# A change to a kernel

A Trainium2 kernel in raw Bass. Each change is traced through the code before it is run; then its result is given, and at the end why.

## The inputs

From the reference program:

~~~python
D_MODEL = 1024
BATCH = 1
SEQ = 512
DEPTH = 1
DEC_BATCH = 1
DEC_SEQ = 32
PAST_LEN = 256
CHUNK = 64
RET_HEADS = 4
RET_HEAD_DIM = 128
RET_WIDTH = RET_HEADS * RET_HEAD_DIM
CONV_WIDTH = D_MODEL - RET_WIDTH
MIX_WIDTH = RET_WIDTH + CONV_WIDTH
IN_WIDTH = 4 * RET_WIDTH + 2 * CONV_WIDTH
CONV_KERNEL = 31
ROPE_BASE = 10000.0
PEER_HEADS = 8
PEER_KEYS = 128
PEER_EXPERTS = PEER_KEYS * PEER_KEYS
PEER_TOPK = 16
PEER_KEY_DIM = 128
PEER_BLOCK = 256
EPS = 1e-6
kernel_name = 'retention_conformer_peer_stream'
_drawn_inputs = setup_inputs
def setup_inputs(seed: int = 0) -> dict:
    key = jax.random.key(seed)
    ks = jax.random.split(key, 20)
    f32 = jnp.float32
    nrm = lambda k, shape, scale: scale * jax.random.normal(k, shape, f32)
    return {
        'x_prompt': nrm(ks[0], (BATCH, SEQ, D_MODEL), 1.0),
        'x_sample': nrm(ks[1], (DEC_BATCH, DEC_SEQ, D_MODEL), 1.0),
        'state_retention': nrm(ks[2], (DEPTH, DEC_BATCH, RET_HEADS, RET_HEAD_DIM, RET_HEAD_DIM), 1.0),
        'state_conv': nrm(ks[3], (DEPTH, DEC_BATCH, CONV_KERNEL - 1, CONV_WIDTH), 0.5),
        'norm_mix': 1.0 + nrm(ks[4], (DEPTH, D_MODEL), 0.02),
        'w_in': nrm(ks[5], (DEPTH, D_MODEL, IN_WIDTH), D_MODEL ** -0.5),
        'ret_gn_gain': 1.0 + nrm(ks[6], (DEPTH, RET_WIDTH), 0.02),
        'conv_dw': nrm(ks[7], (DEPTH, CONV_KERNEL, CONV_WIDTH), CONV_KERNEL ** -0.5),
        'conv_dw_bias': nrm(ks[8], (DEPTH, CONV_WIDTH), 0.02),
        'conv_ln_gain': 1.0 + nrm(ks[9], (DEPTH, CONV_WIDTH), 0.02),
        'conv_ln_bias': nrm(ks[10], (DEPTH, CONV_WIDTH), 0.02),
        'w_out': nrm(ks[11], (DEPTH, MIX_WIDTH, D_MODEL), MIX_WIDTH ** -0.5),
        'norm_ffn': 1.0 + nrm(ks[12], (DEPTH, D_MODEL), 0.02),
        'peer_query': nrm(ks[13], (DEPTH, D_MODEL, PEER_HEADS * 2 * PEER_KEY_DIM), D_MODEL ** -0.5),
        'peer_sub_keys': nrm(ks[14], (DEPTH, PEER_HEADS, 2, PEER_KEYS, PEER_KEY_DIM), PEER_KEY_DIM ** -0.5),
        'peer_down': nrm(ks[15], (DEPTH, PEER_EXPERTS, D_MODEL), D_MODEL ** -0.5),
        'peer_up': nrm(ks[16], (DEPTH, PEER_EXPERTS, D_MODEL), PEER_HEADS ** -0.5),
        'norm_final': 1.0 + nrm(ks[17], (D_MODEL,), 0.02),
    }
def setup_inputs(seed=0):
    import zlib
    import numpy as np
    out = dict(_drawn_inputs(seed))
    spreads = {}
    factors = {'ret_gn_gain': 39.269,
     'conv_ln_gain': 35.795,
     'conv_ln_bias': 33.03,
     'norm_final': 24.163,
     'norm_ffn': 17.891}
    for name, (base, spread) in spreads.items():
        noise = np.random.default_rng([zlib.crc32(name.encode()), seed]).standard_normal(out[name].shape)
        drawn = base * np.exp(spread * noise) if base else spread * noise
        out[name] = __import__('jax').numpy.asarray(drawn.astype(out[name].dtype))
    for name, factor in factors.items():
        out[name] = (out[name] * factor).astype(out[name].dtype)
    return out
~~~

## The kernel

This version passes the check below. Parts that the changes do not touch are left out, as marked.

~~~python
import math
from contextlib import ExitStack
import numpy as np
import concourse.bass as bass
from concourse import mybir
FP32 = mybir.dt.float32
U32 = mybir.dt.uint32
ALU = mybir.AluOpType
ACT = mybir.ActivationFunctionType
AX = mybir.AxisListType
P = 128
D = 1024
KD = D // P
SEQ, DEC = 512, 32
T = SEQ + DEC
TILES = SEQ // P + 1
ROWS = [P] * (SEQ // P) + [DEC]
SAMPLE = TILES - 1
PAST = 256
HEADS, HD = 4, 128
RW = HEADS * HD
CW = D - RW
CT = CW // P
TAPS = 31
PAD = TAPS - 1
SEC = 512
SECTIONS = (4 * RW + 2 * CW + D) // SEC
S_Q, S_K, S_V, S_G, S_A, S_B, S_OUT = 0, 1, 2, 3, 4, 5, 6
WEIGHT_ORDER = [S_A, S_B, S_Q, S_K, S_G, S_V, S_OUT, S_OUT + 1]
WSLOTS = 3
PH, KEYS, TOPK = 8, 128, 16
EXPERTS = KEYS * KEYS
FOLDED = P // DEC
HT = TILES - 1
VT = HT * PH + PH // FOLDED
HEAD_W = KD * 2 * KEYS
EPS = 1e-6
LOWEST = -3.0e38
SLOTS = 8
GROUP = 4
GROUPS = TOPK // GROUP
DIAGS = 8
BUFS = HT
PROJ = 6
def shape_constants():
# ... lines 46 to 51 left out
    for t in range(TILES):
        r = ROWS[t]
        trig[:r, t, 0] = np.cos(ang[t * P:t * P + r])
        trig[:r, t, 1] = np.sin(ang[t * P:t * P + r])
# ... lines 56 to 62 left out
    for h in range(HEADS):
# ... lines 64 to 66 left out
        key_decay[:DEC, 1, h] = np.exp(log_gamma[h] * (DEC - 1.0 - i[:DEC])) * scale
    ident = np.eye(P, dtype=f)
    fold = (np.arange(P)[:, None] % DEC == np.arange(P)[None, :]).astype(f)
    iota = np.broadcast_to(np.arange(TOPK, dtype=f), (P, TOPK))
    parts = [trig.reshape(P, -1), decay.reshape(P, -1), cross.reshape(P, -1), key_decay.reshape(P, -1),
             ident, fold, iota]
    return np.concatenate(parts, axis=1).astype(f)
C_TRIG = 0
C_DECAY = C_TRIG + TILES * HD
C_CROSS = C_DECAY + HEADS * P
C_KDEC = C_CROSS + HEADS * P
C_IDENT = C_KDEC + 2 * HEADS
C_FOLD = C_IDENT + P
C_IOTA = C_FOLD + P
C_WIDTH = C_IOTA + TOPK
G_MIX = 0
G_RET = G_MIX + KD
G_BIAS = G_RET + HEADS
G_LNG = G_BIAS + CT
G_LNB = G_LNG + CT
G_TAPS = G_LNB + CT
G_WIDTH = G_TAPS + CT * TAPS
def gammas(length):
    return [float(np.exp(np.log1p(-np.exp2(-5.0 - h)) * length)) for h in range(HEADS)]
def retention_schedule():
    def head(t):
        return [("ret_qT", t), ("ret_kT", t)] if t < TILES else []
    def out(t):
        return [("ret_out", t), ("ret_state", t)] if 0 <= t else []
    def scores(t):
        return [("ret_scores", t)] if t < TILES else []
    def back(t):
        return [("ret_yT", t)] if 0 <= t else []
    v = [[("qkvg", S_V, t)] for t in range(TILES)]
    order = v[0] + [("ln_mean", 0), ("ln_mean", 1)] + head(0) + v[1] + [("ln_var", 0), ("ln_var", 1)] + scores(0) + v[2]
    for t in range(1, TILES + 1):
        order += head(t) + out(t - 1) + scores(t) + back(t - 1)
        if t + 2 < TILES:
            order += v[t + 2]
    return order
def psum_jobs():
    jobs = [(("norm_t", t, i), "dve") for t in range(TILES) for i in range(2)]
    for s in (S_A, S_B):
        jobs += [(("glu", s, c), "act") for c in range(CT + 1)]
    for s in (S_Q, S_K, S_G):
        jobs += [(("qkvg", s, t), "act") for t in range(TILES)]
    jobs += [(name, "act" if name[0] == "qkvg" else "dve") for name in retention_schedule()]
    by = {"mix_out": "dve", "ffn_t": "act", "query": "act", "scores": "dve"}
    jobs += [(step, by[step[0]]) for step in TRANSITION if step[0] != "sum"]
    return jobs
def transition():
    def norm(t):
        return [("ffn_t", t, 0), ("ffn_t", t, 1), ("query", t)]
    mix = [("mix_out", t, i) for t in range(TILES) for i in range(2)]
    order = mix[0:3] + norm(0) + mix[3:4] + [("scores", 0)] + mix[4:5] + norm(1) + mix[5:6] + [("scores", 1)] + mix[6:]
    for t in range(2, TILES):
        order += [("sum", t - 2)] + norm(t) + [("scores", t)]
    return order + [("sum", GROUPS - 1)]
TRANSITION = transition()
JOBS = psum_jobs()
JOB = {name: n for n, (name, _) in enumerate(JOBS)}
EMPTIED = {}
_seen = {"dve": 0, "act": 0}
for _name, _by in JOBS:
    _seen[_by] += 1
    EMPTIED[_name] = _seen[_by]
BANKS = 7
FIRST_SUM = JOB[("mix_out", SAMPLE, 1)] + 1
Q_BANKS = 4
BANK = {name: n % BANKS if n < FIRST_SUM else Q_BANKS + (n - FIRST_SUM) % 3 for name, n in JOB.items()}
BEFORE = {}
_last = {}
for _name, _by in JOBS:
    if BANK[_name] in _last:
        BEFORE[_name] = _last[BANK[_name]]
    _last[BANK[_name]] = (_name, _by)
def build(nc, x_prompt, x_sample, state_ret, conv_state, weights, head_weights, params, consts, gain_ffn, gain_final,
          experts, y_prompt, y_sample, ret_prompt, ret_sample, conv_prompt, conv_sample):
    ctx = ExitStack()
    with ctx:
        def sb(name, shape, dt=FP32):
            return ctx.enter_context(nc.sbuf_tensor(name, shape, dt))
        def sem(name):
            return ctx.enter_context(nc.semaphore(name))
        z_at = WSLOTS * KD * SEC
        arena = sb("arena", [P, SLOTS * 2 * D + 2 * (HEAD_W + 2 * KEYS) + 2 * T + 2 * D])
        w_ring = arena[:, 0:z_at].rearrange("p (s k n) -> p s k n", s=WSLOTS, k=KD)
        z = arena[:, z_at:z_at + TILES * 4 * SEC].rearrange("p (t s n) -> p t s n", t=TILES, s=4)
        ring_rows = arena[:, 0:SLOTS * 2 * D].rearrange("p (s d) -> p s d", s=SLOTS)
        at = SLOTS * 2 * D
        head_w = []
        for i in range(2):
            head_w.append((arena[:, at:at + HEAD_W].rearrange("p (k n) -> p k n", k=KD),
                           arena[:, at + HEAD_W:at + HEAD_W + 2 * KEYS].rearrange("p (s n) -> p s n", s=2),
                           arena[:, at:at + HEAD_W + 2 * KEYS]))
            at += HEAD_W + 2 * KEYS
        queryT = arena[:, at:at + 2 * T].rearrange("p (s t) -> p s t", s=2)
        at += 2 * T
# ... lines 165 to 168 left out
        def scratch4(n):
            return scratch[:, n * RW:(n + 1) * RW].rearrange("p (h d) -> p h d", h=HEADS)
        q_rot, k_rot, k_dec, qT, kT, sc_dec, o_norm = (scratch4(n) for n in range(7))
        qT_cross = [scratch4(7), scratch4(8)]
# ... lines 173 to 180 left out
        row_gain = region_b[:, at:at + D]
        scores = region_b[:, at + D:at + D + HT * 2 * KEYS].rearrange("p (t s n) -> p t s n", t=HT, s=2)
        at += CT * (SEQ + PAD)
        u_s = region_b[:, at:at + CT * (DEC + PAD)].rearrange("p (c t) -> p c t", c=CT)
# ... lines 185 to 210 left out
        ident = cst[:, C_IDENT:C_FOLD]
# ... lines 212 to 232 left out
        ps = ctx.enter_context(nc.psum_tensor("ps", [P, 8, SEC], FP32))
        def bank(name):
            return ps[:, BANK[name], :]
        def rows_of(slot):
            return ring_rows[:, (slot + SLOTS // 2) % SLOTS]
# ... lines 238 to 284 left out
        def slot_filled(vt, k):
            return vt * (TOPK // SLOTS * 16) + 16 * (k // SLOTS + 1)
        block = ctx.enter_context(nc.Block())
        @block.sync
        def _(sp):
            sp.dma_start(xs[:, 0:SAMPLE, :], x_prompt.rearrange("(t p) d -> p t d", p=P)).then_inc(s_x, 16)
            sp.dma_start(xs[0:DEC, SAMPLE, :], x_sample).then_inc(s_x, 16)
            sp.dma_start(par[:, :], params).then_inc(s_par, 16)
            sp.dma_start(cst[:, :], consts).then_inc(s_cst, 16)
            for n, s in enumerate(WEIGHT_ORDER):
# ... lines 295 to 300 left out
                if WEIGHT_ORDER[n] == S_OUT + 1:
# ... lines 302 to 306 left out
                    sp.dma_start(row_gain, gain_ffn.to_broadcast([P, D])).then_inc(s_gain, 16)
            sp.wait_ge(s_by["dve"], EMPTIED[("ret_yT", SAMPLE)])
            sp.dma_start(head_w[0][2], head_weights[0]).then_inc(s_hw[0], 16)
            sp.dma_start(head_w[1][2], head_weights[1]).then_inc(s_hw[1], 16)
# ... lines 311 to 313 left out
            for j in range(1, FOLDED):
                sp.dma_start(hn[j * DEC:(j + 1) * DEC, SAMPLE, :], hn[0:DEC, SAMPLE, :]).then_inc(s_rep, 16)
            sp.dma_start(row_gain, gain_final.to_broadcast([P, D])).then_inc(s_gain2, 16)
            for head in range(2, PH):
                sp.wait_ge(s_proj, (head - 1) * PROJ)
                sp.dma_start(head_w[1][2], head_weights[head]).then_inc(s_hw[1], 16)
            for t in range(TILES):
                sp.wait_ge(s_yout, t + 1)
                out = y_prompt[t * P:(t + 1) * P, :] if t < SAMPLE else y_sample
                sp.dma_start(out, xs[0:ROWS[t], t, :]).then_inc(s_out, 16)
            sp.wait_ge(s_out, 16 * TILES)
            sp.wait_ge(s_convout, 32)
            sp.wait_ge(s_retout, 32)
        @block.gpsimd
        def _(pool):
            nc.gpsimd.memset(neg_half[:, :], -0.5)
            pool.drain()
            def inverse_root(out, in_, rows, n, ready):
                nc.gpsimd.tensor_scalar(out=out, in0=in_, scalar1=1.0 / n, scalar2=EPS, op0=ALU.mult, op1=ALU.add)
                pool.drain()
                width = out.shape[-1]
                power = neg_half[0:rows, 0:1]
                nc.gpsimd.tensor_tensor(out=out, in0=out, in1=power if width == 1 else power.to_broadcast([rows, width]),
                                        op=ALU.pow).then_inc(ready, 1)
# ... lines 338 to 342 left out
            def retention_root(t):
                pool.wait_ge(s_ostat, t + 1)
                inverse_root(ret_rstd[0:ROWS[t], :], mv[0:ROWS[t], :, 1], ROWS[t], 1, s_orstd)
            for t in range(TILES):
                r = ROWS[t]
                pool.wait_ge(s_by["act"], EMPTIED[("qkvg", S_K, t)])
                if t:
                    pool.wait_ge(s_pe, JOB[("ret_kT", t - 1)] + 1)
                cos = trig[0:r, t, 0].unsqueeze(1).to_broadcast([r, HEADS, half])
                sin = trig[0:r, t, 1].unsqueeze(1).to_broadcast([r, HEADS, half])
# ... lines 353 to 364 left out
                if t:
                    retention_root(t - 1)
                    pool.wait_ge(s_pe, JOB[("ret_state", t - 1)] + 1)
                kd = key_decay[0:r, 1 if t == SAMPLE else 0].unsqueeze(2).to_broadcast([r, HEADS, HD])
                nc.gpsimd.tensor_tensor(out=k_dec[0:r], in0=k_rot[0:r], in1=kd, op=ALU.mult).then_inc(s_kdec, 1)
            retention_root(SAMPLE)
            def mixed_root(t):
                pool.wait_ge(s_sq, TILES + t + 1)
                c = TILES + t
                inverse_root(rstd[0:ROWS[t], c:c + 1], sq_sum[0:ROWS[t], c:c + 1], ROWS[t], D, s_rstd)
            def gathers(vt, m, lo=0, hi=TOPK):
                if lo == 0:
                    pool.wait_ge(s_idx, vt + 1)
                    pool.nop(nofuse=True)
                for k in range(lo, hi):
                    if not (isinstance(vt, int) and vt == 0 and k < SLOTS):
                        pool.wait_ge(s_used, vt * TOPK + (k - SLOTS + 1))
                        pool.nop(nofuse=True)
                    pool.indirect_dma_start(rows_of(k % SLOTS), None, experts,
                                            bass.IndirectOffsetOnAxis(ap=expert[:, m, k:k + 1], axis=0))\
                        .then_inc(s_slot[k % SLOTS], 16)
            def final_root(t):
                pool.wait_ge(s_sq, 2 * TILES + t + 1)
                c = 2 * TILES + t
                inverse_root(rstd[0:ROWS[t], c:c + 1], sq_sum[0:ROWS[t], c:c + 1], ROWS[t], D, s_rstd)
            mixed_root(0)
            mixed_root(1)
# ... lines 392 to 395 left out
            gathers(0, 0, SLOTS // 2, TOPK)
            for m in range(1, HT):
                gathers(m, m)
            with pool.Fori(1, PH) as head:
                for m in range(HT):
                    gathers(head * HT + m, m)
            for vt in range(PH * HT, VT):
                gathers(vt, vt % BUFS)
            for t in range(TILES):
                final_root(t)
        @block.scalar
        def _(act):
            def square_sum(src, col, rows, junk):
                nc.scalar.activation(junk, src, ACT.Square, accum_out=sq_sum[0:rows, col:col + 1]).then_inc(s_sq, 1)
            def emptied(ins):
                ins.then_inc(s_by["act"], 1)
            def filled(name):
                act.wait_ge(s_pe, JOB[name] + 1)
            act.wait_ge(s_x, 32)
            for t in range(TILES):
                square_sum(xs[0:ROWS[t], t], t, ROWS[t], hn[0:ROWS[t], t])
            for s in (S_A, S_B):
                func, scale = (ACT.Copy, 0.5) if s == S_A else (ACT.Tanh, 0.5)
# ... lines 419 to 427 left out
            def rows_in(s, t):
                r = ROWS[t]
                filled(("qkvg", s, t))
                src = bank(("qkvg", s, t))[0:r]
                if s == S_G:
                    if t >= 2:
                        act.wait_ge(s_gate, t - 1)
                    nc.scalar.activation(gate_tanh[0:r, t % 2], src, ACT.Tanh, scale=0.5)
                    emptied(nc.scalar.activation(z[0:r, t, s], src, ACT.Copy, scale=0.5))
                else:
                    emptied(nc.scalar.activation(z[0:r, t, s], src, ACT.Copy))
            for s in (S_Q, S_K, S_G):
                for t in range(TILES):
                    rows_in(s, t)
            rows_in(S_V, 0)
            act.wait_ge(s_by["dve"], EMPTIED[("ln_mean", 1)])
            for c in range(CT):
                nc.scalar.activation(yT[:, HEADS + c, :], conv[:, c, :], ACT.Square).then_inc(s_csq, 1)
            rows_in(S_V, 1)
            act.wait_ge(s_by["dve"], EMPTIED[("ln_var", 1)])
            nc.scalar.activation(deviation, var[:, :], ACT.Sqrt).then_inc(s_dev, 1)
            rows_in(S_V, 2)
            act.wait_ge(s_yh, 1)
            for c in range(CT):
                nc.scalar.activation(yT[:, HEADS + c, :], conv[:, c, :], ACT.Tanh).then_inc(s_yt, 1)
            rows_in(S_V, 3)
            rows_in(S_V, 4)
            def mixed_squares(t):
                act.wait_ge(s_by["dve"], EMPTIED[("mix_out", t, 1)])
                square_sum(xs[0:ROWS[t], t], TILES + t, ROWS[t], hn[0:ROWS[t], t])
            def query_rows(t):
                r = ROWS[t]
                for i in range(2):
                    name = ("ffn_t", t, i)
                    filled(name)
                    src = bank(name).rearrange("p (k t) -> p k t", k=4)[:, :, 0:r]
                    emptied(nc.scalar.activation(hT[:, 4 * i:4 * i + 4, t * P:t * P + r], src, ACT.Copy))
                filled(("query", t))
                src = bank(("query", t))[:, 0:2 * P].rearrange("p (s t) -> p s t", s=2)[:, :, 0:r]
                emptied(nc.scalar.activation(queryT[:, :, t * P:t * P + r], src, ACT.Copy))
            def later_query(head, i):
                act.wait_ge(s_proj, (head - 1) * PROJ + (i + 1))
                act.nop(nofuse=True)
                if i < 2:
                    dst, src = queryT[:, i, 0:SEQ], ps[:, Q_BANKS + i, :]
                else:
                    dst = queryT[:, :, SEQ:T]
                    src = ps[:, Q_BANKS + 2, 0:2 * DEC].rearrange("p (s t) -> p s t", s=2)
                nc.scalar.activation(dst, src, ACT.Copy).then_inc(s_queries, 1)
            def head_tile(vt, m, base, behind=()):
                act.wait_ge(s_idx, vt + 1)
                act.nop(nofuse=True)
                nc.scalar.activation(gate[:, m, :], best_kept[:, m, :], ACT.Exp, bias=neg_max[:, m:m + 1],
                                     accum_out=gate_sum[:, m:m + 1]).then_inc(s_exp, 1)
                for g in range(GROUPS):
                    group = vt * GROUPS + g
                    act.wait_ge(s_poly, group + 1)
                    nc.scalar.activation(gl_tanh[:, :], gl[:, 2, :], ACT.Tanh, scale=math.sqrt(2.0 / math.pi))\
                        .then_inc(s_tanh, 1)
                    act.wait_ge(s_wt, group + 1)
                    act.nop(nofuse=True)
                    for i in range(GROUP):
                        k = g * GROUP + i
                        if not (isinstance(vt, int) and vt == 0 and k < DIAGS):
                            act.wait_ge(s_used, vt * TOPK + (k - DIAGS + 1))
                        nc.scalar.activation(diag[:, k % DIAGS, :], base, ACT.Copy, scale=weight[:, g % 2, i:i + 1])\
                            .then_inc(s_diag, 1)
                    if g < len(behind):
                        behind[g]()
            def prompt_head(head, last=False):
                for m in range(HT):
                    queries = [lambda i=i: later_query(head + 1, i) for i in range(3)]
                    head_tile(head * HT + m, m, ident, queries if m == 1 and not last else ())
            mixed_squares(0)
            query_rows(0)
            mixed_squares(1)
            query_rows(1)
            mixed_squares(2)
            mixed_squares(3)
            def behind_first():
                mixed_squares(SAMPLE)
                query_rows(2)
            head_tile(0, 0, ident, [behind_first, lambda: query_rows(3), lambda: query_rows(4)])
            head_tile(1, 1, ident, [lambda i=i: later_query(1, i) for i in range(3)])
            for m in range(2, HT):
                head_tile(m, m, ident)
            with act.Fori(1, PH - 1) as head:
                prompt_head(head)
            prompt_head(PH - 1, last=True)
            head_tile(VT - 2, (VT - 2) % BUFS, fold)
            act.wait_ge(s_acc, VT - 2)
            for t in range(SAMPLE):
                square_sum(xs[0:ROWS[t], t], 2 * TILES + t, ROWS[t], hn[0:ROWS[t], t])
            head_tile(VT - 1, (VT - 1) % BUFS, fold)
            act.wait_ge(s_acc, VT)
            square_sum(xs[0:DEC, SAMPLE], 2 * TILES + SAMPLE, DEC, hn[0:DEC, SAMPLE])
        @block.vector
        def _(dve):
            v = nc.vector
            def emptied(ins):
                ins.then_inc(s_by["dve"], 1)
            def filled(name):
                dve.wait_ge(s_pe, JOB[name] + 1)
            v.memset(ones_cw[:, :], 1.0 / CW)
            v.memset(u_p[:, :, 0:PAD], 0.0).then_inc(s_setup, 1)
            dve.wait_ge(s_par, 16)
            v.tensor_scalar(out=half_ln[:, :], in0=par[:, G_LNG:G_TAPS], scalar1=0.5, scalar2=None, op0=ALU.mult)
            for t in range(TILES):
                r = ROWS[t]
                dve.wait_ge(s_rstd, t + 1)
                v.tensor_scalar(out=hn[0:r, t], in0=xs[0:r, t], scalar1=rstd[0:r, t:t + 1], scalar2=None,
                                op0=ALU.mult).then_inc(s_hn, 1)
            for t in range(TILES):
                r = ROWS[t]
                for i in range(2):
                    name = ("norm_t", t, i)
# ... lines 544 to 550 left out
            for c in range(CT):
                v.scalar_tensor_tensor(out=u_p[:, c, PAD:PAD + SEQ], in0=conv[:, c, 0:SEQ], scalar=1.0,
                                       in1=u_p[:, c, PAD:PAD + SEQ], op0=ALU.add, op1=ALU.mult)
            v.scalar_tensor_tensor(out=u_s[:, :, PAD:PAD + DEC], in0=conv[:, :, SEQ:T], scalar=1.0,
                                   in1=u_s[:, :, PAD:PAD + DEC], op0=ALU.add, op1=ALU.mult).then_inc(s_u, 1)
            dve.drain()
            for j in range(TAPS):
                for c in range(CT):
                    tap = par[:, G_TAPS + c * TAPS + j:G_TAPS + c * TAPS + j + 1]
                    for src, lo, n in ((u_p, 0, SEQ), (u_s, SEQ, DEC)):
                        out = conv[:, c, lo:lo + n]
                        if j == 0:
                            v.tensor_scalar(out=out, in0=src[:, c, 0:n], scalar1=tap,
                                            scalar2=par[:, G_BIAS + c:G_BIAS + c + 1], op0=ALU.mult, op1=ALU.add)
                        else:
                            last = v.scalar_tensor_tensor(out=out, in0=src[:, c, j:j + n], scalar=tap, in1=out,
                                                          op0=ALU.mult, op1=ALU.add)
                if j < TAPS - 1:
                    dve.drain()
            last.then_inc(s_conv, 1)
            for t in range(TILES):
                r = ROWS[t]
                dve.wait_ge(s_by["act"], EMPTIED[("qkvg", S_G, t)])
                v.scalar_tensor_tensor(out=z[0:r, t, S_G], in0=gate_tanh[0:r, t % 2], scalar=1.0, in1=z[0:r, t, S_G],
                                       op0=ALU.add, op1=ALU.mult).then_inc(s_gate, 1)
            def mean_off():
                for i, (lo, hi) in enumerate(((0, SEQ), (SEQ, T))):
                    filled(("ln_mean", i))
                    mean = bank(("ln_mean", i))[:, 0:hi - lo].unsqueeze(1).to_broadcast([P, CT, hi - lo])
                    emptied(v.tensor_tensor(out=conv[:, :, lo:hi], in0=conv[:, :, lo:hi], in1=mean, op=ALU.subtract))
            def variance():
                for i, (lo, hi) in enumerate(((0, SEQ), (SEQ, T))):
                    filled(("ln_var", i))
                    emptied(v.tensor_scalar(out=var[:, lo:hi], in0=bank(("ln_var", i))[:, 0:hi - lo], scalar1=EPS,
                                            scalar2=None, op0=ALU.add))
            def conv_norm():
                dve.wait_ge(s_dev, 1)
# ... lines 588 to 604 left out
            def conv_silu():
                dve.wait_ge(s_yt, CT)
                v.scalar_tensor_tensor(out=yT[:, HEADS:KD, :], in0=yT[:, HEADS:KD, :], scalar=1.0, in1=conv[:, :, :],
                                       op0=ALU.add, op1=ALU.mult).then_inc(s_yconv, 1)
            def four(name, n):
                return bank(name).rearrange("p (h n) -> p h n", h=HEADS)[:, :, 0:n]
# ... lines 611 to 654 left out
            for name in retention_schedule():
# ... lines 656 to 659 left out
                elif name[0].startswith("ret_"):
# ... lines 661 to 663 left out
                    elif name == ("ret_yT", 0):
                        conv_silu()
            def mix_add(t, halves=(0, 1)):
                for i in halves:
                    name = ("mix_out", t, i)
                    filled(name)
                    part = xs[0:ROWS[t], t, i * SEC:(i + 1) * SEC]
                    emptied(v.tensor_tensor(out=part, in0=bank(name)[0:ROWS[t]], in1=part, op=ALU.add))
            def peer_norm(t):
                r = ROWS[t]
                dve.wait_ge(s_rstd, TILES + t + 1)
                v.scalar_tensor_tensor(out=hn[0:r, t], in0=xs[0:r, t], scalar=rstd[0:r, TILES + t:TILES + t + 1],
                                       in1=row_gain[0:r, :], op0=ALU.mult, op1=ALU.mult).then_inc(s_hn, 1)
            def first_scores(t):
                name = ("scores", t)
                filled(name)
                if t < SAMPLE:
                    src = bank(name)[:, 0:2 * KEYS].rearrange("p (s n) -> p s n", s=2)
                    emptied(v.tensor_copy(scores[:, t], src))
                else:
                    src = bank(name)[:, 0:2 * DEC].rearrange("p (s n) -> p s n", s=2)
                    dst = sampleT.rearrange("p (s n) -> p s n", s=2)[:, :, 0:DEC]
                    emptied(v.tensor_copy(dst, src))
                dve.drain()
            def later_scores(head):
                for s in range(2):
                    dve.wait_ge(s_proj, (head - 1) * PROJ + (4 + s))
                    dve.nop(nofuse=True)
                    src = ps[:, Q_BANKS + s, :].rearrange("p (t n) -> p t n", t=HT)
                    v.tensor_copy(scores[:, :, s, :], src).then_inc(s_scored, 1)
                dve.wait_ge(s_proj, head * PROJ)
                dve.nop(nofuse=True)
                for s in range(2):
                    last = v.tensor_copy(sampleT[:, bass.ds(head * DEC + s * PH * DEC, DEC)],
                                         ps[:, Q_BANKS + 2, s * DEC:(s + 1) * DEC])
                last.then_inc(s_scored, 1)
                dve.drain()
            def top16(values, cut, best, index):
                v.max(best[:, 0:8], values)
                dve.drain()
                v.max_index(index[:, 0:8], best[:, 0:8], values)
                v.match_replace(cut, best[:, 0:8], values, LOWEST)
                dve.drain()
                v.max(best[:, 8:16], cut)
                dve.drain()
                v.max_index(index[:, 8:16], best[:, 8:16], cut)
            def choose(place, u, between=()):
                between = list(between)
                def pause():
                    if between:
                        between.pop(0)()
                top16(scores[:, place, 0, :], sc_cut[:, 0, :], top_s[:, 0, :], top_i[:, 0, :])
                pause()
                top16(scores[:, place, 1, :], sc_cut[:, 1, :], top_s[:, 1, :], top_i[:, 1, :])
                dve.drain()
                v.tensor_copy(top_f[:, :, :], top_i[:, :, :])
                v.tensor_tensor(out=cand[:, :].rearrange("p (a b) -> p a b", a=TOPK),
                                in0=top_s[:, 0, :].unsqueeze(2).to_broadcast([P, TOPK, TOPK]),
                                in1=top_s[:, 1, :].unsqueeze(1).to_broadcast([P, TOPK, TOPK]), op=ALU.add)
                dve.drain()
                pause()
                top16(cand[:, :], cand_cut[:, :], best_s[:, :], best_i[:, :])
                dve.drain()
                pause()
                v.tensor_copy(best_kept[:, u, :], best_s[:, :])
                v.tensor_scalar(out=neg_max[:, u:u + 1], in0=best_s[:, 0:1], scalar1=-1.0, scalar2=None, op0=ALU.mult)
                v.tensor_scalar(out=pair_i[:, 0, :], in0=best_i[:, :], scalar1=4, scalar2=None,
                                op0=ALU.logical_shift_right)
                v.tensor_scalar(out=pair_i[:, 1, :], in0=best_i[:, :], scalar1=TOPK - 1, scalar2=None,
                                op0=ALU.bitwise_and)
                dve.drain()
                v.tensor_copy(pair_f[:, :, :], pair_i[:, :, :])
                dve.drain()
                for s in range(2):
                    v.tensor_tensor(out=picks[:, s], in0=pair_f[:, s, :].unsqueeze(2).to_broadcast([P, TOPK, TOPK]),
                                    in1=iota.unsqueeze(1).to_broadcast([P, TOPK, TOPK]), op=ALU.is_equal)
                dve.drain()
                for s in range(2):
                    v.tensor_tensor(out=picks[:, s], in0=picks[:, s],
                                    in1=top_f[:, s, :].unsqueeze(1).to_broadcast([P, TOPK, TOPK]), op=ALU.mult)
                dve.drain()
                v.tensor_reduce(out=picked[:, :, :], in_=picks[:, :, :, :], axis=AX.X, op=ALU.add)
                dve.drain()
                v.scalar_tensor_tensor(out=expert_f[:, :], in0=picked[:, 0, :], scalar=float(KEYS), in1=picked[:, 1, :],
                                       op0=ALU.mult, op1=ALU.add)
                dve.drain()
                v.tensor_copy(expert[:, u, :], expert_f[:, :]).then_inc(s_idx, 1)
                for rest in between:
                    rest()
            def soft(vt, m):
                dve.wait_ge(s_exp, vt + 1)
                dve.nop(nofuse=True)
                v.reciprocal(gate_sum[:, m:m + 1], gate_sum[:, m:m + 1])
                dve.drain()
                v.tensor_scalar(out=gate[:, m, :], in0=gate[:, m, :], scalar1=gate_sum[:, m:m + 1], scalar2=0.5,
                                op0=ALU.mult, op1=ALU.mult)
            def weigh(vt, m, tile, g):
                group = vt * GROUPS + g
                for i in range(GROUP):
                    k = g * GROUP + i
                    dve.wait_ge(s_slot[k % SLOTS], slot_filled(vt, k))
                    v.tensor_tensor_reduce(out=product[:, i % 2], in0=rows_of(k % SLOTS)[:, 0:D], in1=hn[:, tile],
                                           scale=1.0, scalar=0.0, op0=ALU.mult, op1=ALU.add,
                                           accum_out=dots[:, i:i + 1])
                    if i % 2:
                        dve.drain()
                x = dots[:, 0:GROUP]
                v.tensor_tensor(out=gl[:, 0, :], in0=x, in1=x, op=ALU.mult)
                v.tensor_tensor(out=gl[:, 1, :], in0=gate[:, m, g * GROUP:(g + 1) * GROUP], in1=x, op=ALU.mult)
                dve.drain()
                v.tensor_scalar(out=gl[:, 0, :], in0=gl[:, 0, :], scalar1=0.044715, scalar2=1.0, op0=ALU.mult,
                                op1=ALU.add)
                dve.drain()
                v.tensor_tensor(out=gl[:, 2, :], in0=gl[:, 0, :], in1=x, op=ALU.mult).then_inc(s_poly, 1)
                dve.wait_ge(s_tanh, group + 1)
                dve.nop(nofuse=True)
                v.scalar_tensor_tensor(out=weight[:, g % 2, :], in0=gl_tanh[:, :], scalar=1.0, in1=gl[:, 1, :],
                                       op0=ALU.add, op1=ALU.mult).then_inc(s_wt, 1)
                dve.drain()
            def add(vt, m, tile, rows=P):
                dve.wait_ge(s_used, (vt + 1) * TOPK)
                dve.nop(nofuse=True)
                total = ps[0:rows, 2 * (m % 2):2 * (m % 2) + 2, :].rearrange("p b n -> p (b n)")
                v.tensor_tensor(out=xs[0:rows, tile], in0=total, in1=xs[0:rows, tile], op=ALU.add).then_inc(s_acc, 1)
                dve.drain()
            def head_tile(vt, m, tile, before, ahead, rows=P):
                soft(vt, m)
                dve.drain()
                weigh(vt, m, tile, 0)
                add(vt - 1, m - 1, before, rows)
                rest = [lambda g=g: weigh(vt, m, tile, g) for g in range(1, GROUPS)]
                if ahead is None:
                    for group in rest:
                        group()
                else:
                    ahead()
                    choose((m + 2) % BUFS, (m + 2) % BUFS, rest)
            def prompt_head(head, first=0):
                for m in range(first, HT):
                    ahead = (lambda: later_scores(head + 1)) if m == 2 else (lambda: None)
                    head_tile(head * HT + m, m, m, (m - 1) % HT, ahead)
            mix_add(0)
            dve.wait_ge(s_gain, 16)
            peer_norm(0)
            mix_add(1)
            dve.wait_ge(s_retout, 32)
            first_scores(0)
            choose(0, 0, [lambda: peer_norm(1)])
            mix_add(2)
            first_scores(1)
            def first_group():
                soft(0, 0)
                dve.drain()
                weigh(0, 0, 0, 0)
            def scores_and_group(t):
                first_scores(t)
                weigh(0, 0, 0, t - 1)
            choose(1, 1, [lambda: mix_add(3), first_group])
            mix_add(4)
            for t in range(2, TILES):
                peer_norm(t)
            first_scores(2)
            weigh(0, 0, 0, 1)
            choose(2, 2, [lambda: scores_and_group(3), lambda: scores_and_group(4)])
            prompt_head(0, 1)
            with dve.Fori(1, PH - 1) as head:
                prompt_head(head)
            def turned_scores():
                dve.wait_ge(s_turned, 1)
                v.tensor_copy(scores[:, 0:2], ps[:, Q_BANKS, :].rearrange("p (s v n) -> p v s n", s=2, v=2))
                dve.drain()
            last = (PH - 1) * HT
            for m in range(HT):
                ahead = turned_scores if m == 2 else (lambda: None)
                head_tile(last + m, m, m, (m - 1) % HT, ahead)
            dve.wait_ge(s_rep, 16 * (FOLDED - 1))
            head_tile(VT - 2, 0, SAMPLE, SAMPLE - 1, None)
            head_tile(VT - 1, 1, SAMPLE, SAMPLE, None, DEC)
            def final_norm(t):
                r = ROWS[t]
                dve.wait_ge(s_rstd, 2 * TILES + t + 1)
                v.scalar_tensor_tensor(out=xs[0:r, t], in0=xs[0:r, t], scalar=rstd[0:r, 2 * TILES + t:2 * TILES + t + 1],
                                       in1=row_gain[0:r, :], op0=ALU.mult, op1=ALU.mult).then_inc(s_yout, 1)
            dve.wait_ge(s_gain2, 16)
            for t in range(SAMPLE):
                final_norm(t)
            add(VT - 1, 1, SAMPLE, DEC)
            final_norm(SAMPLE)
        @block.tensor
        def _(pe):
            mm = nc.tensor.matmul
            def open_bank(name):
                if name in BEFORE:
                    before, by = BEFORE[name]
                    pe.wait_ge(s_by[by], EMPTIED[before])
                return bank(name)
            def done(ins):
                ins.then_inc(s_pe, 1)
            def section(s):
                n = WEIGHT_ORDER.index(s)
                pe.wait_ge(s_w[n % WSLOTS], 16 * (n // WSLOTS + 1))
                return w_ring[:, n % WSLOTS]
            pe.wait_ge(s_cst, 16)
            def transposes(name, sources, r):
                out = open_bank(name)
                for j, src in enumerate(sources):
                    last = nc.tensor.transpose(out[:, j * P:j * P + r], src, ident[0:r, 0:r])
                done(last)
            def row_transposes(kind, t, i):
                transposes((kind, t, i), [hn[0:ROWS[t], t, k * P:(k + 1) * P] for k in range(4 * i, 4 * i + 4)],
                           ROWS[t])
            for t in range(TILES):
                pe.wait_ge(s_hn, t + 1)
                for i in range(2):
                    row_transposes("norm_t", t, i)
            pe.wait_ge(s_by["dve"], EMPTIED[("norm_t", SAMPLE, 1)])
            for s in (S_A, S_B):
                w = section(s)
# ... lines 882 to 893 left out
            def rows_times(name, lhs, w, r, lo):
                out = open_bank(name)
                for k in range(KD):
                    last = mm(out[0:r, :], lhs[:, k, lo:lo + r], w[:, k, :], start=k == 0, stop=k == KD - 1)
                done(last)
# ... lines 899 to 903 left out
            def channel_sums(kind, source):
                for i, (lo, hi) in enumerate(((0, SEQ), (SEQ, T))):
                    out = open_bank((kind, i))
                    for c in range(CT):
                        last = mm(out[:, 0:hi - lo], ones_cw[:, :], source[:, c, lo:hi], start=c == 0, stop=c == CT - 1)
                    done(last)
# ... lines 910 to 963 left out
            pe.wait_ge(s_yconv, 1)
            pe.wait_ge(s_by["dve"], EMPTIED[("ret_yT", SAMPLE)])
            w_out = [section(S_OUT), section(S_OUT + 1)]
            def sample_scores(out, queries, keys):
                for s in range(2):
                    last = mm(out[:, s * DEC:(s + 1) * DEC], keys[:, s, :], queries[:, s, SEQ:T], start=True, stop=True)
                return last
            def first_query(t):
                r = ROWS[t]
                pe.wait_ge(s_by["act"], EMPTIED[("ffn_t", t, 1)])
                out = open_bank(("query", t))
                for s in range(2):
                    for k in range(KD):
                        last = mm(out[:, s * P:s * P + r], head_w[0][0][:, k, s * KEYS:(s + 1) * KEYS],
                                  hT[:, k, t * P:t * P + r], start=k == 0, stop=k == KD - 1)
                done(last)
            def first_scores(t):
                pe.wait_ge(s_by["act"], EMPTIED[("query", t)])
                out = open_bank(("scores", t))
                keys = head_w[0][1]
                if t == SAMPLE:
                    done(sample_scores(out, queryT, keys))
                    return
                for s in range(2):
                    last = mm(out[:, s * KEYS:(s + 1) * KEYS], queryT[:, s, t * P:(t + 1) * P], keys[:, s, :],
                              start=True, stop=True)
                done(last)
            def later_query(head, i):
                weights = head_w[1][0]
                if isinstance(head, int) and head == 1:
                    pe.wait_ge(s_by["act"], EMPTIED[("query", SAMPLE)])
                    pe.wait_ge(s_by["dve"], EMPTIED[("scores", SAMPLE)])
                else:
                    pe.wait_ge(s_scored, (head - 2) * 3 + (i + 1))
                pe.wait_ge(s_hw[1], head * 16)
                pe.nop(nofuse=True)
                out = ps[:, Q_BANKS + i, :]
                if i < 2:
                    for k in range(KD):
                        last = mm(out, weights[:, k, i * KEYS:(i + 1) * KEYS], hT[:, k, 0:SEQ], start=k == 0,
                                  stop=k == KD - 1)
                else:
                    for s in range(2):
                        for k in range(KD):
                            last = mm(out[:, s * DEC:(s + 1) * DEC], weights[:, k, s * KEYS:(s + 1) * KEYS],
                                      hT[:, k, SEQ:T], start=k == 0, stop=k == KD - 1)
                last.then_inc(s_proj, 1)
            def later_scores(head):
                keys = head_w[1][1]
                for i in range(3):
                    pe.wait_ge(s_queries, (head - 1) * 3 + (i + 1))
                    pe.nop(nofuse=True)
                    out = ps[:, Q_BANKS + i, :]
                    if i < 2:
                        for t in range(HT):
                            last = mm(out[:, t * KEYS:(t + 1) * KEYS], queryT[:, i, t * P:(t + 1) * P], keys[:, i, :],
                                      start=True, stop=True)
                    else:
                        last = sample_scores(out, queryT, keys)
                    last.then_inc(s_proj, 1)
            def sum_up(vt, m, g):
                for k in range(g * GROUP, (g + 1) * GROUP):
                    pe.wait_ge(s_slot[k % SLOTS], slot_filled(vt, k))
                    pe.wait_ge(s_diag, vt * TOPK + (k + 1))
                    for half in range(2):
                        last = mm(ps[:, 2 * (m % 2) + half, :], diag[:, k % DIAGS, :],
                                  rows_of(k % SLOTS)[:, D + half * SEC:D + (half + 1) * SEC], start=k == 0,
                                  stop=k == TOPK - 1)
                    last.then_inc(s_used, 1)
            def head_tile(vt, m, between=()):
                if not isinstance(vt, int) or vt >= 2:
                    pe.wait_ge(s_acc, vt - 1)
                    pe.nop(nofuse=True)
                for g in range(GROUPS):
                    sum_up(vt, m, g)
                    if g < len(between):
                        between[g]()
            def next_head(head, m):
                if m != 1:
                    return ()
                return [lambda: later_query(head + 1, 1), lambda: later_query(head + 1, 2),
                        lambda: later_scores(head + 1)]
            for step in TRANSITION:
                if step[0] == "mix_out":
                    t, i = step[1:]
                    rows_times(step, yT, w_out[i], ROWS[t], t * P)
                    if step == ("mix_out", SAMPLE, 1):
                        pe.drain().then_inc(s_wsec, 2)
                elif step[0] == "ffn_t":
                    pe.wait_ge(s_hn, TILES + step[1] + 1)
                    row_transposes(*step)
                elif step[0] == "query":
                    if step[1] == 0:
                        pe.wait_ge(s_hw[0], 16)
                    first_query(step[1])
                elif step[0] == "scores":
                    first_scores(step[1])
                else:
                    if step[1] == 0:
                        pe.wait_ge(s_by["dve"], EMPTIED[("mix_out", SAMPLE, 1)])
                    sum_up(0, 0, step[1])
            later_query(1, 0)
            for m in range(1, HT):
                head_tile(m, m, between=next_head(0, m))
            with pe.Fori(1, PH - 1) as head:
                for m in range(HT):
                    head_tile(head * HT + m, m, between=next_head(head, m))
                    if m == 0:
                        later_query(head + 1, 0)
            def turn_scores():
                pe.wait_ge(s_scored, (PH - 1) * 3)
                for i in range(4):
                    last = nc.tensor.transpose(ps[:, Q_BANKS, i * P:(i + 1) * P], sampleT[:, i * P:(i + 1) * P],
                                               ident[:, :])
                last.then_inc(s_turned, 1)
            for vt in range((PH - 1) * HT, VT):
                head_tile(vt, vt % BUFS)
                if vt == (PH - 1) * HT:
                    turn_scores()
_INS = ["x_prompt", "x_sample", "state_ret", "conv_state", "weights", "head_weights", "params", "consts", "gain_ffn",
        "gain_final", "experts"]
_OUTS = [("y_prompt", (SEQ, D)), ("y_sample", (DEC, D)), ("ret_prompt", (P, HEADS, HD)), ("ret_sample", (P, HEADS, HD)),
         ("conv_prompt", (P, CT, PAD)), ("conv_sample", (P, CT, PAD))]
def lay_out(inputs):
    a = {k: np.asarray(v) for k, v in inputs.items()}
    w_all = np.concatenate([a["w_in"][0], a["w_out"][0]], axis=1)
    weights = w_all.reshape(KD, P, SECTIONS, SEC).transpose(2, 1, 0, 3)
    queries = a["peer_query"][0].reshape(KD, P, PH, 2 * KEYS).transpose(2, 1, 0, 3).reshape(PH, P, HEAD_W)
    keys = a["peer_sub_keys"][0].transpose(0, 3, 1, 2).reshape(PH, P, 2 * KEYS)
    def columns(x):
        return x.reshape(-1, P).T
    taps = a["conv_dw"][0].reshape(TAPS, CT, P).transpose(2, 1, 0).reshape(P, CT * TAPS)
    params = np.concatenate([columns(a["norm_mix"][0]), columns(a["ret_gn_gain"][0]), columns(a["conv_dw_bias"][0]),
                             columns(a["conv_ln_gain"][0]), columns(a["conv_ln_bias"][0]), taps], axis=1)
# ... lines 1098 to 1106 left out
    }
    return {k: np.ascontiguousarray(v) for k, v in out.items()}
def program(nc, arrays):
    args = [nc.dram_tensor(n, arrays[n].shape, FP32, kind="ExternalInput").ap() for n in _INS]
    args += [nc.dram_tensor(n, shape, FP32, kind="ExternalOutput").ap() for n, shape in _OUTS]
    build(nc, *args)
    return nc
def kernel(**inputs):
    import concourse.bacc as bacc
    from concourse.bass_utils import run_bass_kernel_spmd
    arrays = lay_out(inputs)
    nc = program(bacc.Bacc("TRN2", target_bir_lowering=False, num_devices=1), arrays)
    r = run_bass_kernel_spmd(nc, [arrays], core_ids=[0]).results[0]
    ret = [r[n].transpose(1, 0, 2)[None, None] for n in ("ret_prompt", "ret_sample")]
    conv = [r[n].transpose(2, 1, 0).reshape(1, 1, PAD, CW) for n in ("conv_prompt", "conv_sample")]
    return (r["y_prompt"][None], r["y_sample"][None], ret[0], ret[1], conv[0], conv[1])
~~~

## The check

Each version is built for the chip and then run in the instruction-level simulator with its race detector on. The run must end, and the outputs must be finite and agree with the reference within bounds. A version can fail by a data race, a semaphore race, a deadlock, NaN or inf, wrong values, a read of memory that it has not written, or a refusal by the build. The simulator fills memory that was never written with NaN and refuses most reads of bytes that still belong to an earlier tile.

## Change 1, to the kernel above

~~~diff
--- before.py
+++ after.py
@@ -115,13 +115,21 @@
     jobs += [(step, by[step[0]]) for step in TRANSITION if step[0] != "sum"]
     return jobs
 def transition():
-    def norm(t):
-        return [("ffn_t", t, 0), ("ffn_t", t, 1), ("query", t)]
-    mix = [("mix_out", t, i) for t in range(TILES) for i in range(2)]
-    order = mix[0:3] + norm(0) + mix[3:4] + [("scores", 0)] + mix[4:5] + norm(1) + mix[5:6] + [("scores", 1)] + mix[6:]
-    for t in range(2, TILES):
-        order += [("sum", t - 2)] + norm(t) + [("scores", t)]
-    return order + [("sum", GROUPS - 1)]
+    def mix(t, i):
+        return [("mix_out", t, i)]
+    def turn(t):
+        return [("ffn_t", t, 0), ("ffn_t", t, 1)]
+    def query(t):
+        return [("query", t)]
+    def scores(t):
+        return [("scores", t)]
+    def sums(vt, g):
+        return [("sum", vt, g)]
+    order = mix(0, 0) + mix(0, 1) + mix(1, 0) + turn(0) + query(0) + mix(1, 1) + scores(0)
+    order += mix(2, 0) + turn(1) + query(1) + mix(2, 1) + scores(1) + mix(3, 0) + mix(3, 1)
+    order += turn(2) + mix(4, 0) + query(2) + mix(4, 1) + scores(2) + sums(0, 0) + turn(3)
+    order += sums(0, 1) + query(3) + sums(0, 2) + scores(3) + sums(0, 3) + turn(4)
+    return order + sums(1, 0) + query(4) + sums(1, 1) + scores(4)
 TRANSITION = transition()
 JOBS = psum_jobs()
 JOB = {name: n for n, (name, _) in enumerate(JOBS)}
@@ -131,7 +139,7 @@
     _seen[_by] += 1
     EMPTIED[_name] = _seen[_by]
 BANKS = 7
-FIRST_SUM = JOB[("mix_out", SAMPLE, 1)] + 1
+FIRST_SUM = JOB[("scores", 2)]
 Q_BANKS = 4
 BANK = {name: n % BANKS if n < FIRST_SUM else Q_BANKS + (n - FIRST_SUM) % 3 for name, n in JOB.items()}
 BEFORE = {}
@@ -455,13 +463,15 @@
             def mixed_squares(t):
                 act.wait_ge(s_by["dve"], EMPTIED[("mix_out", t, 1)])
                 square_sum(xs[0:ROWS[t], t], TILES + t, ROWS[t], hn[0:ROWS[t], t])
-            def query_rows(t):
+            def turned_rows(t):
                 r = ROWS[t]
                 for i in range(2):
                     name = ("ffn_t", t, i)
                     filled(name)
                     src = bank(name).rearrange("p (k t) -> p k t", k=4)[:, :, 0:r]
                     emptied(nc.scalar.activation(hT[:, 4 * i:4 * i + 4, t * P:t * P + r], src, ACT.Copy))
+            def first_query(t):
+                r = ROWS[t]
                 filled(("query", t))
                 src = bank(("query", t))[:, 0:2 * P].rearrange("p (s t) -> p s t", s=2)[:, :, 0:r]
                 emptied(nc.scalar.activation(queryT[:, :, t * P:t * P + r], src, ACT.Copy))
@@ -498,19 +508,19 @@
                 for m in range(HT):
                     queries = [lambda i=i: later_query(head + 1, i) for i in range(3)]
                     head_tile(head * HT + m, m, ident, queries if m == 1 and not last else ())
-            mixed_squares(0)
-            query_rows(0)
-            mixed_squares(1)
-            query_rows(1)
+            for t in range(2):
+                mixed_squares(t)
+                turned_rows(t)
+                first_query(t)
             mixed_squares(2)
             mixed_squares(3)
-            def behind_first():
-                mixed_squares(SAMPLE)
-                query_rows(2)
-            head_tile(0, 0, ident, [behind_first, lambda: query_rows(3), lambda: query_rows(4)])
-            head_tile(1, 1, ident, [lambda i=i: later_query(1, i) for i in range(3)])
-            for m in range(2, HT):
-                head_tile(m, m, ident)
+            turned_rows(2)
+            first_query(2)
+            head_tile(0, 0, ident, [lambda: mixed_squares(SAMPLE), lambda: turned_rows(3), lambda: first_query(3)])
+            head_tile(1, 1, ident, [lambda: turned_rows(4), lambda: first_query(4), lambda: later_query(1, 0),
+                                    lambda: later_query(1, 1)])
+            head_tile(2, 2, ident, [lambda: later_query(1, 2)])
+            head_tile(3, 3, ident)
             with act.Fori(1, PH - 1) as head:
                 prompt_head(head)
             prompt_head(PH - 1, last=True)
@@ -815,17 +825,28 @@
                 soft(0, 0)
                 dve.drain()
                 weigh(0, 0, 0, 0)
-            def scores_and_group(t):
-                first_scores(t)
-                weigh(0, 0, 0, t - 1)
-            choose(1, 1, [lambda: mix_add(3), first_group])
+            choose(1, 1, [lambda: mix_add(3), lambda: peer_norm(2), first_group])
             mix_add(4)
-            for t in range(2, TILES):
-                peer_norm(t)
             first_scores(2)
+            peer_norm(3)
             weigh(0, 0, 0, 1)
-            choose(2, 2, [lambda: scores_and_group(3), lambda: scores_and_group(4)])
-            prompt_head(0, 1)
+            choose(2, 2, [lambda: peer_norm(4), lambda: weigh(0, 0, 0, 2)])
+            weigh(0, 0, 0, 3)
+            soft(1, 1)
+            dve.drain()
+            weigh(1, 1, 1, 0)
+            add(0, 0, 0)
+            first_scores(3)
+            choose(3, 3, [lambda g=g: weigh(1, 1, 1, g) for g in range(1, GROUPS)])
+            soft(2, 2)
+            dve.drain()
+            weigh(2, 2, 2, 0)
+            add(1, 1, 1)
+            first_scores(4)
+            weigh(2, 2, 2, 1)
+            later_scores(1)
+            choose(0, 0, [lambda: weigh(2, 2, 2, 2), lambda: weigh(2, 2, 2, 3)])
+            prompt_head(0, 3)
             with dve.Fori(1, PH - 1) as head:
                 prompt_head(head)
             def turned_scores():
@@ -1059,12 +1080,16 @@
                 elif step[0] == "scores":
                     first_scores(step[1])
                 else:
-                    if step[1] == 0:
+                    if step[1:] == (0, 0):
                         pe.wait_ge(s_by["dve"], EMPTIED[("mix_out", SAMPLE, 1)])
-                    sum_up(0, 0, step[1])
+                    sum_up(step[1], step[1], step[2])
             later_query(1, 0)
-            for m in range(1, HT):
-                head_tile(m, m, between=next_head(0, m))
+            sum_up(1, 1, 2)
+            later_query(1, 1)
+            sum_up(1, 1, 3)
+            later_query(1, 2)
+            head_tile(2, 2, [lambda: later_scores(1)])
+            head_tile(3, 3)
             with pe.Fori(1, PH - 1) as head:
                 for m in range(HT):
                     head_tile(head * HT + m, m, between=next_head(head, m))
~~~

### Trace

1. Hunks in the diff's order.
- `transition()` has new step lists. `mix_out` for tile 4 moves around `turn(2)` and `query(2)`. The "sum" steps carry (vt, g) and include `sums(1, 0)` and `sums(1, 1)`. This alters JOB, BANK and BEFORE.
- `FIRST_SUM = JOB[("scores", 2)]` changes where the three-bank rotation 4..6 starts.
- ACT: `query_rows` is split into `turned_rows` and `first_query`, with new `behind` lists for head tiles 0, 1 and 2. It touches hT, queryT, `s_by["act"]` and s_queries.
- DVE: tiles 0 to 2 of head 0 are written out by hand, with `first_scores(3)`, `first_scores(4)` and `later_scores(1)` placed among `weigh`, `add` and `choose`. It touches scores, sampleT, hn, `s_by["dve"]`, s_used waits, s_acc and s_scored.
- PE: `sum_up(step[1], step[1], step[2])`, then by hand `later_query(1, 0)`, `sum_up(1, 1, 2)`, `later_query(1, 1)`, `sum_up(1, 1, 3)`, `later_query(1, 2)` and two head tiles.

2. Banks. The jobs before the transition are 10 norm_t, 10 glu, 15 qkvg and 39 retention, so 74 in all, and 74 % 7 = 4. In order: mix00 4, mix01 5, mix10 6, ffn00 0, ffn01 1, query0 2, mix11 3, scores0 4, mix20 5, ffn10 6, ffn11 0, query1 1, mix21 2, scores1 3, mix30 4, mix31 5, ffn20 6, ffn21 0, mix40 1, query2 2, mix41 3. From `FIRST_SUM`: scores2 4, ffn30 5, ffn31 6, query3 4, scores3 5, ffn40 6, ffn41 4, query4 5, scores4 6.

3. Does sum(0, 0) start banks 0 and 1 before they are read out? Bank 1 was mix40 and bank 3 was mix41, both covered by `pe.wait_ge(s_by["dve"], EMPTIED[("mix_out", SAMPLE, 1)])` under `step[1:] == (0, 0)`. Bank 0 was ffn21, and `first_query(2)` waits for `EMPTIED[("ffn_t", t, 1)]`. Bank 2 was query2, for which `first_scores(2)` waits on ACT before sum(1, ·). All four banks are free.

4. Do the EMPTIED counts match the engines' real order? DVE jobs: mix00, 01, 10, 11, scores0, mix20, 21, scores1, mix30, 31, 40, 41, scores2, 3, 4. DVE code: `mix_add(0)`, `mix_add(1)`, `first_scores(0)`, `mix_add(2)`, `first_scores(1)`, `mix_add(3)` inside choose(1), `mix_add(4)`, `first_scores(2)`, (3), (4). These agree. ACT does ffn, ffn, query for each tile 0 to 4, in both places.

5. First part of the new schedule: can it progress? PE's turn(2) needs `s_hn` at 8, which is `peer_norm(2)` at the second pause of choose(1, 1). That needs mixed_root(2), issued by Pool in lines 392 to 395 (left out). Their order against any wait on the weight sections is unseen and is not judged. ACT's `mixed_squares(3)` needs mix31, added at the first pause, and PE issues mix31 before turn(2). ACT's `turned_rows(2)` then `first_query(2)` precede head tile 0, and their inputs precede `first_group` on DVE. Granted those roots, this part moves.

6. Tile 0's groups. DVE does `first_scores(2)`, `peer_norm(3)`, `weigh(0,0,0,1)`. PE does sum(0,0), turn(3), sum(0,1), query(3), sum(0,2), scores(3), sum(0,3). ACT does mixed_squares(SAMPLE) after group 0, turned_rows(3) after group 1 and first_query(3) after group 2. For k = 8 the gather waits s_used 1, met by sum(0,0). scores(3) waits for ACT's query3, emptied behind group 2, whose polynomial comes from `weigh(0,0,0,2)` in choose(2, 2). `weigh(0,0,0,3)` follows. s_used reaches 16 after sum(0,3).

7. Tile 1's first half. PE: turn(4) needs `s_hn` 10 from `peer_norm(4)`, done in choose(2, 2). sum(1,0) needs diag 20, from ACT's group 4 after `weigh(1,1,1,0)`. Its rows need s_used 9 to 12, which are met. query(4) is in bank 5, whose BEFORE is scores3 on DVE: `first_scores(3)` follows `add(0, 0, 0)`, which waits s_used 16, also met. sum(1,1) needs diag 24: group 5 comes from `weigh(1,1,1,1)` in choose(3, 3). ACT's `first_query(4)` is behind group 5, after those diagonals, so scores(4) gets its queryT. PE finishes TRANSITION with s_used = 16 + 8 = 24.

8. What does PE do next? It runs `later_query(1, 0)`. With `isinstance(head, int) and head == 1` it takes
`pe.wait_ge(s_by["act"], EMPTIED[("query", SAMPLE)])`, which is met, and
`pe.wait_ge(s_by["dve"], EMPTIED[("scores", SAMPLE)])`.
The second value is the very last DVE count, and only DVE's `first_scores(4)` can bring it. Which DVE work stands in front of that call?

9. DVE order after `first_scores(3)`: `choose(3, 3, ...)` with weigh(1,1,1,1..3), `soft(2, 2)`, `weigh(2, 2, 2, 0)`, `add(1, 1, 1)`, then `first_scores(4)`.
- `add(1, 1, 1)` has `dve.wait_ge(s_used, (vt + 1) * TOPK)`, that is 32.
- s_used goes from 24 to 28 in `sum_up(1, 1, 2)` and to 32 in `sum_up(1, 1, 3)`. Both stand on PE behind `later_query(1, 0)`.
- DVE stops even sooner. `weigh(2,2,2,0)` waits for slot 0 to be filled for vt = 2. Pool's gather for vt = 2, k = 0 has `pool.wait_ge(s_used, vt * TOPK + (k - SLOTS + 1))` = 32 - 7 = 25, and the count is 24.

10. Can anything release the cycle? No other instruction increments s_used before the sums of tile 1's groups 2 and 3, and each engine's waits hold its later instructions. ACT can produce group 6 and 7 diagonals as far as its own waits allow: `behind` has `later_query(1, 0)` after group 6, waiting s_proj 1, which PE never gives. So PE waits for DVE's scores(4), and DVE waits for Pool's rows and then s_used 32, while both hang on PE. The numbers are fixed by program order, not by timing. The old code differed: DVE emptied scores(4) inside choose(2, 2), before anything needed s_used past 16.

11. Remaining places, briefly. After the stop point DVE's `later_scores(1)` would need s_proj up to 6, from PE's `later_scores(1)` behind group 0 of tile 2. It is placed after `weigh(2,2,2,1)`, and that part is not reached. `prompt_head(0, 3)` would continue at m = 3 with `add(2 ...)`, and the `choose` counts 0, 1, 2, 3, 0 then 1 match the slots.

12. Weighing. Banks and counts hold up. The certain fault is the three-engine cycle with s_used frozen at 24: PE at `later_query(1, 0)`, DVE in tile 2's first `weigh`, and Pool at the gather of vt = 2, k = 0. It occurs on every schedule, after finite work that shows no unordered access. The unseen Pool lines could only stop it earlier, in the same way. The forecast is a hang.

Verdict before the run: it deadlocks (chance of passing: 3 in 100).

### Result

The version deadlocked.

~~~text
DeadlockException: Deadlock detected!
simulate(): machine quiescent with 5 timeline(s) still parked — deadlock:
  Core 0: PE waits for DVE, DVE waits for ACT, ACT waits for PE.
  The program has branches, so an instruction said to be still to come may never run.
  Core 0: PE is stuck at I-5918 (EventSemaphore, just before kernel.py:1024): s_by_dve (Sem112) is 58 and must be >= 59. DVE I-3272 (TensorCopy, kernel.py:696) would add 1, but comes 48 instructions after I-3220, where DVE is stuck.
  Core 0: DVE is stuck at I-3220 (EventSemaphore, just before kernel.py:790): s_tanh (Sem153) is 7 and must be >= 8. ACT I-1484 (Activation, kernel.py:495) would add 1, but comes 2 instructions after I-1481, where ACT is stuck; 48 more instructions would add to it.
  Core 0: ACT is stuck at I-1481 (EventSemaphore, just before kernel.py:486): s_proj (Sem136) is 0 and must be >= 1. PE I-5926 (Matmult, kernel.py:1024) would add 1, but comes 8 instructions after I-5918, where PE is stuck; 11 more instructions would add to it.
  Core 0: PL is stuck at I-452 (EventSemaphore, just before kernel.py:391): s_used (Sem151) is 24 and must be >= 25. PE I-5930 (Matmult, kernel.py:1050) would add 1, but comes 11 instructions after I-5918, where PE is stuck; 199 more instructions would add to it.
  Core 0: SP is stuck at I-88 (DMACopy, kernel.py:327): s_proj (Sem136) is 0 and must be >= 6. PE I-5926 (Matmult, kernel.py:1024) would add 1, but comes 8 instructions after I-5918, where PE is stuck; 11 more instructions would add to it.
~~~

## Trying a fix

Steps 8 to 10 found the knot: PE waits in `later_query(1, 0)` for `s_by_dve` 59. The message stops DVE sooner, in `weigh(1, 1, 1, 3)` with `s_tanh` 7 of 8, because ACT waits for `s_proj` 1. `first_scores(4)` must precede that group.

~~~diff
--- before.py
+++ after.py
@@ -838,10 +838,10 @@
             add(0, 0, 0)
             first_scores(3)
-            choose(3, 3, [lambda g=g: weigh(1, 1, 1, g) for g in range(1, GROUPS)])
+            choose(3, 3, [lambda: weigh(1, 1, 1, 1), lambda: weigh(1, 1, 1, 2), lambda: first_scores(4),
+                          lambda: weigh(1, 1, 1, 3)])
             soft(2, 2)
             dve.drain()
             weigh(2, 2, 2, 0)
             add(1, 1, 1)
-            first_scores(4)
             weigh(2, 2, 2, 1)
             later_scores(1)
~~~

`scores(4)` needs only tile 1's group 1 diagonals and ACT's `first_query(4)`, both ahead of the new place, so `s_by_dve` reaches 59 and `later_query(1, 0)` runs. ACT then passes `s_proj` 1, and s_used can reach 32 before tile 2's rows and `add(1, 1, 1)`. The order of DVE's bank jobs stays the same, and sampleT is not shared with `choose`. The remaining risk is a hazard in the part that the deadlock hid, such as `later_scores(1)`; recounting its waits shows none. Chance of passing: 90 in 100.

The patched version passed the check.

The run confirms that the reordered program ends with right outputs in the simulator; it was not run on a chip. The patch cures the ring. In `choose(3, 3, ...)` the third pause now holds `first_scores(4)`, so the increment of `s_idx` for tile 3 stands behind PE's `scores(4)`, and `weigh(1, 1, 1, 3)` follows that increment. The try's sentence that sampleT is not shared with `choose` rests partly on the left-out lines that allocate it; the printed `choose` does not name it. "`first_scores(4)` must precede that group" holds while ACT's `later_query(1, 0)` stays behind group 6 and PE's `later_query(1, 0)` waits for `s_by_dve` 59. Moving `later_query(1, 0)` on both PE and ACT behind group 7 alone would leave a ring: DVE's `soft(2, 2)` stands before `first_scores(4)` and would wait for ACT's Exp of tile 2, behind the same wait for `s_proj` 1.

## Why change 1 failed

Every engine passes its waits in program order, as the code shows, so a ring of waits holds on any timing. Before the change, DVE emptied `scores(4)` while still in tile 0's groups, and ACT's `later_query(1, 0)` stood behind tile 1's group 0. A chip would hang too: the Trainium skill's page on debugging hangs names unsatisfiable semaphore waits as a usual cause.

The trace in hindsight. The trace has PE's wait and the misplaced `first_scores(4)` right, but closes the ring through a later wait than the real one, so its steps 9, 10 and 12 hold only in part.

Step 9's "DVE stops even sooner. `weigh(2,2,2,0)` waits for slot 0" is false: DVE stops before that, inside `choose(3, 3, ...)`. Step 10 names the right ACT wait, `later_query(1, 0)` after group 6 with `s_proj` 1, but does not close the ring with it. Its "group 6 and 7 diagonals" holds for group 6 alone, since ACT stops before group 7's tanh. Its "DVE waits for Pool's rows and then s_used 32" is false for the same reason. Step 12's "DVE in tile 2's first `weigh`" repeats this, and its "three-engine cycle" is PE, DVE and ACT, not Pool.

The result confirms `s_used` 24 against 25, and settles step 5's doubt about the left-out Pool lines: they stopped nothing earlier. Step 9's ring through `s_used` is gone in the patched version too.

To carry over. When work is reordered across engines by hand, list for each blocking wait what its producer must first get through, including callbacks placed between another engine's groups. Here `later_query(1, 0)` behind ACT's group 6 made DVE's group 7 depend on PE.
